# A change to a kernel

A Trainium2 kernel in Tile. Each change is traced through the code before it is run; then its result is given, and at the end why.

## The inputs

From the reference program:

~~~python
D_MODEL = 1024
BATCH = 1
SEQ = 256
DEPTH = 2
CHUNK = 64
Q_BLOCK = 128
D_RNN = 1024
N_RNN_BLOCKS = 8
RNN_BLOCK = D_RNN // N_RNN_BLOCKS
CONV_WIDTH = 4
LRU_C = 8.0
N_HEADS = 16
HEAD_DIM = 64
D_ATTN = N_HEADS * HEAD_DIM
D_FF = 2816
EPS = 1e-6
N_BRANCH = 2
OFF_LRU_X = 0
OFF_LRU_G = OFF_LRU_X + D_RNN
OFF_Q = OFF_LRU_G + D_RNN
OFF_K = OFF_Q + D_ATTN
OFF_V = OFF_K + D_ATTN
OFF_F = OFF_V + D_ATTN
OFF_GATE = OFF_F + N_HEADS
D_IN = OFF_GATE + N_BRANCH * D_MODEL
kernel_name = "hybrid_rglru_fox_macaron_encoder"
_drawn_inputs = setup_inputs
def setup_inputs(seed: int = 0) -> dict:
    key = jax.random.key(seed)
    ks = jax.random.split(key, 24)
    L, D, F = DEPTH, D_MODEL, D_FF
    nrm = lambda k, shape, fan_in: jax.random.normal(k, shape, jnp.float32) * (fan_in ** -0.5)
    gain = lambda k, shape: 1.0 + 0.02 * jax.random.normal(k, shape, jnp.float32)
    small = lambda k, shape: 0.01 * jax.random.normal(k, shape, jnp.float32)
    u = jax.random.uniform(ks[13], (L, D_RNN), jnp.float32, 0.9, 0.999)
    a0 = u ** (1.0 / LRU_C)
    lam = jnp.log(a0) - jnp.log1p(-a0)
    return {
        "x": jax.random.normal(ks[0], (BATCH, SEQ, D), jnp.float32),
        "g_ffn1": gain(ks[1], (L, D)),
        "w_up1": nrm(ks[2], (L, D, 2 * F), D),
        "w_down1": nrm(ks[3], (L, F, D), F),
        "g_mix": gain(ks[4], (L, D)),
        "w_in": nrm(ks[5], (L, D, D_IN), D),
        "b_gate": small(ks[6], (L, N_BRANCH * D)),
        "conv_w": nrm(ks[7], (L, CONV_WIDTH, D_RNN), CONV_WIDTH),
        "conv_b": small(ks[8], (L, D_RNN)),
        "w_a": nrm(ks[9], (L, N_RNN_BLOCKS, RNN_BLOCK, RNN_BLOCK), RNN_BLOCK),
        "b_a": small(ks[10], (L, D_RNN)),
        "w_x": nrm(ks[11], (L, N_RNN_BLOCKS, RNN_BLOCK, RNN_BLOCK), RNN_BLOCK),
        "b_x": small(ks[12], (L, D_RNN)),
        "lam": lam,
        "g_q": gain(ks[14], (L, HEAD_DIM)),
        "g_k": gain(ks[15], (L, HEAD_DIM)),
        "b_forget": jax.random.uniform(ks[16], (L, N_HEADS), jnp.float32, 1.0, 6.0),
        "w_lru_out": nrm(ks[17], (L, D_RNN, D), D_RNN),
        "w_attn_out": nrm(ks[18], (L, D_ATTN, D), D_ATTN),
        "w_o": nrm(ks[19], (L, D, D), D),
        "g_ffn2": gain(ks[20], (L, D)),
        "w_up2": nrm(ks[21], (L, D, 2 * F), D),
        "w_down2": nrm(ks[22], (L, F, D), F),
    }
def setup_inputs(seed=0):
    import zlib
    import numpy as np
    out = dict(_drawn_inputs(seed))
    spreads = {}
    factors = {'g_ffn1': 4.358,
     'g_mix': 5.119,
     'b_gate': 8.0,
     'conv_b': 2.969,
     'b_a': 8.0,
     'b_x': 8.0,
     'g_q': 8.0,
     'g_k': 8.0,
     'g_ffn2': 5.22}
    for name, (base, spread) in spreads.items():
        noise = np.random.default_rng([zlib.crc32(name.encode()), seed]).standard_normal(out[name].shape)
        drawn = base * np.exp(spread * noise) if base else spread * noise
        out[name] = __import__('jax').numpy.asarray(drawn.astype(out[name].dtype))
    for name, factor in factors.items():
        out[name] = (out[name] * factor).astype(out[name].dtype)
    return out
~~~

## The kernel

This version passes the check below. Parts that the changes do not touch are left out, as marked.

~~~python
from contextlib import ExitStack
import concourse.bass as bass
import concourse.tile as tile
from concourse import mybir
from concourse._compat import with_exitstack
from concourse.masks import make_identity
F32 = mybir.dt.float32
F32R = mybir.dt.float32r
U16 = mybir.dt.uint16
AF = mybir.ActivationFunctionType
ALU = mybir.AluOpType
AX = mybir.AxisListType
P = 128
D = 1024
KD = D // P
T = 256
NT = T // P
L = 2
FF = 2816
H = 16
DH = 64
EPS = 1e-6
OFF_LX, OFF_LG, OFF_Q, OFF_K, OFF_V, OFF_F = 0, 1024, 2048, 3072, 4096, 5120
OFF_GA = OFF_F + H
OFF_GB = OFF_GA + D
BIG = 1e30
FMAX = 3.0e38
RING = 6
RAW = 5
NSLOT = 12
NNAT = 4
NTMP = 3
NLIVE = 2
LEAD = 3
SLACK = 2.5
IDLE = 1.6
HSTEP = 3.0
LATE = 1.0
LAT = 0.3
LSIG = 2.6
POW = 2.3
SUMWAIT = 2.0
WARM0 = 10
WARM1 = 8
class Chain:
    def __init__(self, gen, ready, eng, bg, late):
        self.gen, self.ready, self.eng, self.bg, self.late = gen, ready, eng, bg, late
        self.over = False
        self.wait = None
class Rec:
    def __init__(self):
        self.user, self.free = None, False
class Sched:
    def __init__(self):
        self.t = {"p": 0.0, "a": 0.0, "d": 0.0, "g": 0.0}
        self.chains = []
        self.cur = None
        self.split = None
        self.table = "silu"
    @property
    def now(self):
        return self.t["p"]
    def use(self, eng, cost, dep=0.0):
        self.t[eng] = max(self.t[eng], dep, self.now) + cost
        return self.t[eng] + (LAT if eng != "p" else 0.0)
    def func(self, table):
        if table != self.table:
            self.table = table
            self.t["a"] = max(self.t["a"], self.now) + 1.3
    def busy(self, eng):
        return self.t[eng] - self.now
    def add(self, gen, ready=0.0, eng="p", bg=False, late=0.0):
        c = Chain(gen, ready, eng, bg, late)
        self.chains.append(c)
        return c
    def step(self, c, force=False):
        if force and c.wait is not None:
            self.need(c.wait)
        up, self.cur = self.cur, c
        c.wait = None
        try:
            r = next(c.gen)
            if isinstance(r, tuple):
                c.ready, c.eng = r
            else:
                c.wait = r
        except StopIteration:
            c.over = True
            self.chains.remove(c)
        self.cur = up
    def may(self, c):
        if c.wait is not None:
            if not c.wait.over:
                return False
            c.ready, c.wait = self.now - c.late, None
        if c.eng == "p":
            return c.ready + c.late <= self.now
        if c.bg and self.busy(c.eng) > SLACK:
            return False
        return c.ready <= max(self.now, self.t[c.eng]) + 0.05
    def hook(self):
        self.split(LEAD, None)
        for bg in (False, True):
            for c in list(self.chains):
                n = 0
                while c.bg == bg and not c.over and n < 6 and self.may(c):
                    self.step(c)
                    n += 1
        self.split(RING + 1, IDLE)
    def need(self, c):
        while not c.over:
            if c.wait is None:
                self.t["p"] = max(self.now, c.ready if c.eng == "p" else 0.0)
            self.step(c, True)
    def claim(self, ring, n):
        if len(ring) >= n:
            old = ring.pop(0)
            while not old.free:
                assert old.user is not None and old.user is not self.cur
                self.step(old.user, True)
        r = Rec()
        r.user = self.cur
        ring.append(r)
        return r
def act_c(n, ap=0):
    return 0.11 + 0.000833 * n + 0.093 * ap
def dve_c(n):
    return 0.09 + 0.00104 * n
# ... lines 129 to 135 left out
):
    nc = tc.nc
    S = Sched()
    const = ctx.enter_context(tc.tile_pool(name="const", bufs=1))
    raw_p = ctx.enter_context(tc.tile_pool(name="raw", bufs=RAW))
    whi_p = ctx.enter_context(tc.tile_pool(name="whi", bufs=RING))
    wlo_p = ctx.enter_context(tc.tile_pool(name="wlo", bufs=RING))
    slot_p = ctx.enter_context(tc.tile_pool(name="slot", bufs=1))
    nat_p = ctx.enter_context(tc.tile_pool(name="nat", bufs=NNAT))
    tmp_p = ctx.enter_context(tc.tile_pool(name="tmp", bufs=NTMP))
    att_p = ctx.enter_context(tc.tile_pool(name="att", bufs=NLIVE))
    sm_p = ctx.enter_context(tc.tile_pool(name="sm", bufs=2))
    dram = ctx.enter_context(tc.tile_pool(name="dram", bufs=1, space=bass.MemoryType.DRAM))
    ps_x = ctx.enter_context(tc.tile_pool(name="ps_x", bufs=2, space=bass.MemoryType.PSUM))
    ps_y = ctx.enter_context(tc.tile_pool(name="ps_y", bufs=2, space=bass.MemoryType.PSUM))
    ps_z = ctx.enter_context(tc.tile_pool(name="ps_z", bufs=4, space=bass.MemoryType.PSUM))
    cnt = [0]
    def nm(s):
        cnt[0] += 1
        return f"{s}_{cnt[0]}"
    def new(pool, shape, tag, dt=F32):
        return pool.tile(shape, dt, tag=tag, name=nm(tag))
    nat_ring, z_ring, y_ring, x_ring, tmp_ring = [], [], [], [], []
    held = [None]
    def new_nat(n=512):
        r = S.claim(nat_ring, NNAT)
        return new(nat_p, [P, n], "nat"), r
    def new_tmp(shape=None):
        r = S.claim(tmp_ring, NTMP)
        return new(tmp_p, shape or [P, 512], "tmp"), r
    def bank(pool, tag):
        return pool.tile([P, 512], F32, tag=tag, name=nm(tag))
    def ybank():
        r = S.claim(y_ring, 2)
        return bank(ps_y, "y"), r
    def zbank():
        r = S.claim(z_ring, 4)
        return bank(ps_z, "z"), r
    free_slots = list(range(NSLOT))
    def slot(shape, dt=F32):
        i = free_slots.pop(0)
        t = slot_p.tile(shape, dt, tag=f"s{i}", name=nm(f"s{i}"))
        return [t, i]
    def free(s):
        free_slots.append(s[1])
        s[0] = None
    def f32(ap):
        return ap.bitcast(F32)
    def bc(ap, n):
        return ap.unsqueeze(2).to_broadcast([ap.shape[0], ap.shape[1], n])
    hcs = []
    def plan(w, r0, c0, nk, ncol):
        hcs.append((w[r0:r0 + nk * P, c0:c0 + ncol].rearrange("(k p) n -> p k n", p=P), nk, ncol))
    def plan_block(w, c0, ncol=512):
        nk = 1024 // ncol
        for i in range(KD // nk):
            plan(w, i * nk * P, c0, nk, ncol)
    def plan_group(w, c0):
        for hf in range(2):
            plan_block(w, c0 + 512 * hf)
    CH = [(c * 512, min(512, FF - c * 512)) for c in range(6)]
    def plan_down(w, c):
        r0, n = CH[c]
        for hf in range(2):
            for i in range(n // 256):
                plan(w, r0 + 256 * i, hf * 512, 2, 512)
    def plan_ffn(wu, wd):
        for c, (f0, n) in enumerate(CH):
            plan_block(wu, f0, n)
            plan_block(wu, FF + f0, n)
            if c == 5:
                for hf in range(2):
                    for i in range(2):
                        plan(wd, CH[4][0] + 256 * i, hf * 512, 2, 512)
                    plan(wd, CH[5][0], hf * 512, 2, 512)
            elif c:
                plan_down(wd, c - 1)
# ... lines 213 to 229 left out
    NHC = len(hcs)
    raws = {}
    his = {}
    ready = {}
    used = [0] * NHC
    nxt = {"dma": 0, "hi": 0, "lo": 0, "pos": 0}
    def emit_dma(cuts=1):
        i = nxt["dma"]
        if i >= NHC:
            return
        nxt["dma"] += 1
        src, nk, ncol = hcs[i]
        t = new(raw_p, [P, nk, ncol], "raw")
        for c in range(cuts):
            ks = slice(c * nk // cuts, (c + 1) * nk // cuts)
            nc.sync.dma_start(out=t[:, ks], in_=src[:, ks])
        raws[i] = t
    def copy_any(out_, in_, n, dep, fast=False):
        a = max(S.t["a"], dep, S.now) + act_c(n)
        d = max(S.t["d"], dep, S.now) + dve_c(n if not fast else n // 2)
        if d < a:
            nc.vector.tensor_copy(out_, in_)
            S.t["d"] = d
        else:
            nc.scalar.copy(out_, in_)
            S.t["a"] = a
        return min(a, d) + LAT
    def can_hi():
        i = nxt["hi"]
        return i < NHC and i in raws and (i < RING or used[i - RING] == NT)
    def emit_hi():
        i = nxt["hi"]
        nxt["hi"] += 1
        _, nk, ncol = hcs[i]
        hi = new(whi_p, [P, nk, ncol], "whi", F32R)
        nc.scalar.copy(hi, raws[i])
        his[i] = hi, S.use("a", act_c(1024))
    def emit_lo():
        i = nxt["lo"]
        nxt["lo"] += 1
        _, nk, ncol = hcs[i]
        hi, end = his.pop(i)
        lo = new(wlo_p, [P, nk, ncol], "wlo", F32R)
        nc.vector.tensor_tensor(out=lo, in0=raws.pop(i), in1=f32(hi), op=ALU.subtract)
        S.use("d", dve_c(1024), end)
        ready[i] = (hi, lo)
        emit_dma()
    def split(lead, idle):
        if nxt["pos"] < 3:
            lead = 1
        if can_hi() and nxt["hi"] - nxt["pos"] <= lead and (idle is None or S.busy("a") < idle):
            emit_hi()
        i = nxt["lo"]
        if i in his and nxt["lo"] - nxt["pos"] <= lead and his[i][1] <= max(S.now, S.t["d"]) + 0.05 and (
                idle is None or S.busy("d") < idle):
            emit_lo()
    S.split = split
    def first_split(xT, gcol):
        _, nk, ncol = hcs[0]
        raw = raws.pop(0)
        hi, lo = new(whi_p, [P, nk, ncol], "whi", F32R), new(wlo_p, [P, nk, ncol], "wlo", F32R)
        ps, rz = zbank()
        quad(xn[:, 0, :512], ps)
        t, rt = new_tmp([P, 4, P])
        for c in range(2):
# ... lines 295 to 303 left out
        rz.free = rt.free = True
        ready[0] = (hi, lo)
        nxt["hi"] = nxt["lo"] = 1
        emit_dma()
    def get_hc(i):
        while nxt["lo"] <= i:
            if nxt["hi"] == nxt["lo"]:
                assert can_hi()
                emit_hi()
            emit_lo()
        nxt["pos"] = max(nxt["pos"], i)
        return ready[i]
    def visit(i, acc, lhs, k0, tok, first, last, fin=None):
        hi, lo = get_hc(i)
        _, nk, ncol = hcs[i]
        ts = slice(tok * P, tok * P + P)
        for kk in range(nk):
            st, sp = first and kk == 0, last and kk == nk - 1
            nc.tensor.matmul(acc, lhsT=lhs(0, k0 + kk)[:, ts], rhs=hi[:, kk, :], start=st, stop=False)
            nc.tensor.matmul(acc, lhsT=lhs(0, k0 + kk)[:, ts], rhs=lo[:, kk, :], start=False, stop=False)
            nc.tensor.matmul(acc, lhsT=lhs(1, k0 + kk)[:, ts], rhs=hi[:, kk, :], start=False, stop=sp)
            S.use("p", 3 * (ncol / 2400.0 + 0.0027))
            if kk == nk - 1:
                used[i] += 1
                if used[i] == NT:
                    ready.pop(i)
                if fin is not None:
                    fin()
            if kk * ncol % 512 == 0:
                S.hook()
    hpos = [0]
    def take(n):
        i = hpos[0]
        hpos[0] += n
        return i
    def block(lhs, evac, pool, ncol=512, norm=None, mixed=False):
# ... lines 340 to 346 left out
        for tok, i in order:
# ... lines 348 to 351 left out
            def fin():
                held[0] = r
                r.free = evac(tok, acc) is None
            if norm is not None:
                norm.before(tok, i * nk)
            visit(i0 + i, acc, lhs, i * nk, tok, i == 0, i == n - 1, fin if i == n - 1 else None)
    ident = const.tile([P, P], F32, name="ident")
    upper = const.tile([P, P], F32, name="upper")
    ones = const.tile([P, P], F32, name="ones")
    posm = const.tile([P, 2 * P], F32, name="posm")
    sgn = const.tile([P, 1], F32, name="sgn")
    twin = const.tile([2 * H, H], F32, name="twin")
    mhalf = const.tile([P, 8], F32, name="mhalf")
    lft = const.tile([P, NT, P], F32, name="lft")
    NROW = 90
    rows_s = slot([NROW, L, P])
    rows = rows_s[0]
    cols = const.tile([P, L, NROW], F32, name="cols")
    gqm = const.tile([P, L], F32, name="gqm")
    g1row = const.tile([KD, P], F32, name="g1row")
    g1col = const.tile([P, KD], F32, name="g1col")
    bfb = const.tile([P, L, H], F32, name="bfb")
    xn = const.tile([P, NT, D], F32, name="xn")
    ssq = const.tile([P, NT, 2], F32, name="ssq")
    msum = const.tile([P, NT], F32, name="msum")
    rstd = const.tile([P, NT], F32, name="rstd")
    R_G1, R_GM, R_G2, R_CW, R_CB, R_BA, R_BX, R_LAM, R_GQ, R_GK = 0, 8, 16, 24, 56, 64, 72, 80, 88, 89
    def load_rows(l):
        for r0, src in ((R_G1, g_ffn1), (R_GM, g_mix), (R_G2, g_ffn2), (R_CB, conv_b),
                        (R_BA, b_a), (R_BX, b_x), (R_LAM, lam)):
            nc.gpsimd.dma_start(out=rows[r0:r0 + KD, l, :], in_=src[l].rearrange("(k p) -> k p", p=P))
        nc.gpsimd.dma_start(out=rows[R_CW:R_CW + 32, l, :], in_=conv_w[l].rearrange("w (k p) -> (w k) p", p=P))
        for r0, src in ((R_GQ, g_q), (R_GK, g_k)):
            for e in range(2):
                nc.gpsimd.dma_start(out=rows[r0:r0 + 1, l, e * DH:(e + 1) * DH], in_=src[l:l + 1, :])
        nc.gpsimd.dma_start(out=bfb[:, l, :], in_=b_forget[l].partition_broadcast(P))
    def load_x(tok, hf):
        nc.sync.dma_start(out=xn[:, tok, hf * 512:(hf + 1) * 512],
                          in_=x_in[0, tok * P:(tok + 1) * P, hf * 512:(hf + 1) * 512])
    def quad(src, dst_ps, n=4):
        for j in range(n):
            nc.tensor.transpose(dst_ps[:, j * P:(j + 1) * P], src[:, j * P:(j + 1) * P], ident)
        S.use("p", 0.112 * n)
    def k4(ps, n=4):
        return ps.rearrange("p (k t) -> p k t", k=4)[:, :n, :]
    def scale_any(out_, in_, scale, n, fast=False):
        a = max(S.t["a"], S.now) + act_c(n, 1)
        d = max(S.t["d"], S.now) + dve_c(n if not fast else n // 2)
        if d < a:
            nc.vector.tensor_scalar(out=out_, in0=in_, scalar1=scale, scalar2=None, op0=ALU.mult)
            S.t["d"] = d
        else:
            nc.scalar.activation(out_, in_, AF.Copy, scale=scale)
            S.t["a"] = a
        return min(a, d) + LAT
    def split_seg(t, hi, lo, n=512):
        yield S.now, "a"
        nc.scalar.copy(hi, t)
        yield S.use("a", act_c(n)), "d"
        nc.vector.tensor_tensor(out=lo, in0=t, in1=f32(hi), op=ALU.subtract)
        S.use("d", dve_c(n))
    def turn(t, rt, tmp, dst, dep):
        m = tmp.shape[1]
        n = m * P
        yield dep, "a"
        flat = tmp.rearrange("p m t -> p (m t)")
        end = copy_any(flat.bitcast(U16).rearrange("p (e n) -> p e n", e=2),
                       t.bitcast(U16).rearrange("p (n e) -> p e n", e=2), 2 * n, dep)
        t16 = t.bitcast(U16).rearrange("p (m t) -> p m t", t=P)
        nc.sync.dma_start_transpose(out=t16, in_=flat.bitcast(U16))
        yield end + 6.0, "a"
        end = copy_any(dst.bitcast(U16).rearrange("p m (t e) -> p e m t", e=2), t16.rearrange("p (e m) t -> p e m t", e=2),
                       2 * n, S.now)
        rt.free = True
        yield end, "a"
    def xT_chain(tok, hf, gcol, xT, dep):
        xs = xn[:, tok, hf * 512:(hf + 1) * 512]
        yield dep, "p"
        ps, rz = zbank()
        quad(xs, ps)
        yield S.now, "d"
        t, rt = new_tmp([P, 4, P])
        nc.vector.tensor_tensor(out=t, in0=k4(ps), in1=bc(gcol[:, hf * 4:hf * 4 + 4], P), op=ALU.mult)
        rz.free = True
        ks, ts = slice(hf * 4, hf * 4 + 4), slice(tok * P, (tok + 1) * P)
        yield S.use("d", dve_c(512)), "a"
        yield from split_seg(t, xT[0][0][:, ks, ts], xT[1][0][:, ks, ts])
        rt.free = True
    def sum_chain(tok, hf, dep):
# ... lines 441 to 444 left out
        rj.free = True
# ... lines 446 to 453 left out
    def new_xT():
        return [slot([P, KD, T], F32R), slot([P, KD, T], F32R)]
    def pair(t):
        hi, lo = t[0][0], t[1][0]
        return lambda e, k: (lo if e else hi)[:, k, :]
    class Norm:
        def __init__(self, gcol):
            self.gcol, self.xT, self.done, self.sums = gcol, None, {}, {}
        def start(self, tok, hf, dep):
            if self.xT is None:
                self.xT = new_xT()
            self.done[tok, hf] = S.add(xT_chain(tok, hf, self.gcol, self.xT, dep), dep)
            self.sums[tok, hf] = S.add(sum_chain(tok, hf, dep + SUMWAIT), dep + SUMWAIT, "a")
        def lhs(self):
            return pair(self.xT)
        def before(self, tok, k):
            S.need(self.done[tok, k // 4])
        def scaled(self, tok):
            for hf in range(2):
                S.need(self.sums[tok, hf])
        def release(self):
            for s_ in self.xT:
                free(s_)
    def x_update(tok, hf, acc, alpha, nxn):
        xs = xn[:, tok, hf * 512:(hf + 1) * 512]
        nc.vector.scalar_tensor_tensor(out=xs, in0=acc, scalar=alpha, in1=xs, op0=ALU.mult, op1=ALU.add)
        dep = S.use("d", dve_c(512))
        if nxn is None:
            nc.sync.dma_start(out=out[0, tok * P:(tok + 1) * P, hf * 512:(hf + 1) * 512], in_=xs)
        else:
            nxn.start(tok, hf, dep)
    def rs(tok):
        return rstd[:, tok:tok + 1]
    def xbank():
        r = S.claim(x_ring, 2)
        return bank(ps_x, "x"), r
    def ffn(nrm, nxn, mixed=0):
# ... lines 491 to 494 left out
        def h_chain(c, tok, h, rh, dep):
            m = CH[c][1] // P
            hd, rd = new_tmp([P, m, P])
            yield from turn(h, rh, hd, hd, dep)
            ts = slice(tok * P, (tok + 1) * P)
            yield from split_seg(hd, hT[c][0][:, 0, :m, ts], hT[c][0][:, 1, :m, ts], m * P)
            rd.free = True
        def down(c, tok, hf, i0, last):
            m = CH[c][1] // 256
            if (tok, hf) not in dacc:
                dacc[tok, hf] = bank(ps_x, "x") if tok == 0 else bank(ps_y, "y")
            S.need(hch[c, tok])
            src = lambda e, k, h=hT[c][0]: h[:, e, k, :]
            for i in range(m):
                fin = None
                if last and i == m - 1:
                    fin = lambda: x_update(tok, hf, dacc[tok, hf], 0.5, nxn)
                visit(i0 + i, dacc[tok, hf], src, 2 * i, tok, c == 0 and i == 0, last and i == m - 1, fin)
        for c, (f0, n) in enumerate(CH):
            hT[c] = slot([P, 2, 4, T], F32R)
            s = {}
            def ev_g(tok, acc):
                nrm.scaled(tok)
                s[tok] = new_nat(n)
                S.func("silu")
                nc.scalar.activation(s[tok][0], acc, AF.Silu, scale=rs(tok))
                S.use("a", act_c(n, 1))
            def ev_u(tok, acc):
                h, rh = s[tok]
                nc.vector.scalar_tensor_tensor(out=h, in0=acc, scalar=rs(tok), in1=h, op0=ALU.mult, op1=ALU.mult)
                dep = S.use("d", dve_c(n), S.t["a"])
                hch[c, tok] = rh.user = S.add(h_chain(c, tok, h, rh, dep), dep)
            block(lhs, ev_g, xbank if c < mixed else zbank, n, nrm if c == 0 else None, c < mixed)
            block(lhs, ev_u, zbank, n)
            if 0 < c < 5:
                for hf in range(2):
# ... lines 531 to 541 left out
    ones_d = [dram.tile([P, 2, KD // 2, T], F32, name=f"ones_d{hf}") for hf in range(2)]
    def quarters(w):
        return [(e, slice(r, r + 32), slice(r ^ 32, (r ^ 32) + 32)) for e, r in ((0, 64 + 32 * w), (1, 32 * w))]
    def ones_chain():
        for hf in range(2):
            t = slot([P, 2, KD // 2, T])
            for w in range(2):
                for e, one, _ in quarters(w):
# ... lines 550 to 557 left out
    def load_fw(l):
        r, rr = new_tmp([P, KD, H])
        nc.sync.dma_start(out=r, in_=w_in[l, :, OFF_F:OFF_F + H].rearrange("(k p) n -> p k n", p=P))
        w = const.tile([P, KD, 2 * H], F32R, tag="fw", name=nm("fw"))
        fw[l] = w
        yield S.now + 8.0, "a"
        nc.scalar.copy(w[:, :, :H], r)
        yield S.use("a", 0.4), "d"
        nc.vector.tensor_tensor(out=w[:, :, H:], in0=r, in1=f32(w[:, :, :H]), op=ALU.subtract)
        S.use("d", 0.3)
        rr.free = True
    def logsig(dst, src, n):
        e = new(sm_p, [P, n], "ls_e")
        z = new(sm_p, [P, n], "ls_z")
        z2 = new(sm_p, [P, n], "ls_z2")
        p = new(sm_p, [P, n], "ls_p")
        v = nc.vector
        v.scalar_tensor_tensor(out=e, in0=src, scalar=-1.0, in1=src, op0=ALU.mult, op1=ALU.min)
# ... lines 576 to 590 left out
    def mix(l, nrm):
        lhs = nrm.lhs()
        col = lambda r, n=1: cols[:, l, r:r + n]
        done = lambda c: c.over
        wax = slot([P, 2, KD, P])
        nc.sync.dma_start(out=wax[0][:, 0], in_=w_a[l].rearrange("n c d -> c n d"))
        nc.sync.dma_start(out=wax[0][:, 1], in_=w_x[l].rearrange("n c d -> c n d"))
        xr = slot([P, KD, T])
        ri = [slot([P, KD, T]), slot([P, KD, T])]
        conv_c = []
        def lx_chain(hf, tok, nat, dep):
            tmp, rt = new_tmp([P, 4, P])
            yield from turn(nat[0], nat[1], tmp, ri[0][0][:, hf * 4:hf * 4 + 4, tok * P:(tok + 1) * P], dep)
            rt.free = True
        def conv_chain(hf, parts):
# ... lines 606 to 618 left out
        for hf in range(2):
            def ev_lx(tok, acc):
                nrm.scaled(tok)
                nat = new_nat()
                dep = scale_any(nat[0], acc, rs(tok), 512)
                nat[1].user = lxn[tok] = S.add(lx_chain(hf, tok, nat, dep), dep, "a")
                if tok == NT - 1:
                    conv_c.append(S.add(conv_chain(hf, (lxn[0], lxn[1])), dep, "a"))
            block(lhs, ev_lx, xbank, 512, nrm if hf == 0 else None)
        lf = new(sm_p, [P, NT, H], "lf")
        def f_chain():
            fps, rz = zbank()
            for k in range(KD):
                for e in range(2):
                    nc.tensor.matmul(fps[:2 * H, :T], lhsT=fw[l][:, k, :], rhs=lhs(e, k),
                                     start=(k == 0 and e == 0), stop=(k == KD - 1 and e == 1))
            yield S.use("p", 1.8), "d"
            fT, rf = new_tmp([2 * H, T])
            end = copy_any(fT, fps[:2 * H, :T], T, S.now)
            rz.free = True
            yield end, "p"
            fps, rz = zbank()
            for tok in range(NT):
                nc.tensor.matmul(fps[:, tok * H:(tok + 1) * H], lhsT=fT[:, tok * P:(tok + 1) * P], rhs=twin,
# ... lines 643 to 650 left out
        ghT = [None, None]
        gT = slot([P, KD, T])
        cl = new(sm_p, [P, KD], "cl")
        ncl = new(sm_p, [P, KD], "ncl")
        cum = att_p.tile([P, T], F32, tag="cum", name=nm("cum"), bufs=1)
        todo = []
        late = [None]
        def cum_chain(lfs):
            for g in range(4):
                nc.vector.tensor_copy(lft[:, :, g * 32:g * 32 + H], lfs.rearrange("p (t n) -> p t n", n=H))
            yield S.use("d", 0.4), "p"
            ps, rz = zbank()
            nc.tensor.matmul(ps[:, 0:P], lhsT=lft[:, 0, :], rhs=upper, start=True, stop=True)
            nc.tensor.matmul(ps[:, P:T], lhsT=lft[:, 0, :], rhs=ones, start=True, stop=False)
            nc.tensor.matmul(ps[:, P:T], lhsT=lft[:, 1, :], rhs=upper, start=False, stop=True)
            yield S.use("p", 0.75), "a"
            nc.scalar.activation(cum, ps[:, :T], AF.Copy, scale=sgn)
            S.use("a", act_c(T, 1))
            rz.free = True
        def lru_chain():
            for n in range(KD):
                if n % 4 == 0:
                    yield conv_c[n // 4]
                    yield S.t["d"], "p"
                ps, rz = zbank()
                ps = ps.rearrange("p (g t) -> p g t", g=2)
                for g in range(2):
# ... lines 678 to 685 left out
            free(wax)
            th = slot([P, KD, T])
            r, i_, t_ = ri[0][0], ri[1][0], th[0]
            yield S.now, "d"
            ll = new(sm_p, [P, KD], "ll")
            yield from logsig(ll, col(R_LAM, KD), KD)
            nc.vector.tensor_scalar(out=cl, in0=ll, scalar1=-8.0, scalar2=None, op0=ALU.mult)
            nc.vector.tensor_scalar(out=ncl, in0=ll, scalar1=8.0, scalar2=None, op0=ALU.mult)
            lfs = new(sm_p, [P, NT * H], "lfs")
            yield f_c
            yield from logsig(lfs, lf.rearrange("p t n -> p (t n)"), NT * H)
            late[0] = S.add(cum_chain(lfs), S.t["d"], "d")
            for n in range(KD):
# ... lines 699 to 713 left out
            yield S.t["d"], "a"
            for hf in range(2):
                ks = slice(hf * 4, hf * 4 + 4)
                S.func("sqrt")
                nc.scalar.activation(t_[:, ks], t_[:, ks], AF.Sqrt)
                S.use("a", act_c(1024))
            free(xr)
            s_end = S.t["a"]
            while len(todo) < 2 * NT:
                yield S.now + 0.5, "p"
            for c in todo:
                yield c
            for hf in range(2):
                yield S.now, "a"
                ks = slice(hf * 4, hf * 4 + 4)
                S.func("gelu")
                nc.scalar.activation(gT[0][:, ks], gT[0][:, ks], AF.Gelu_apprx_tanh)
                S.use("a", act_c(1024))
            tables[0] = True
            for hf in range(2):
                ks = slice(hf * 4, hf * 4 + 4)
                yield s_end, "d"
                nc.vector.tensor_tensor(out=i_[:, ks], in0=i_[:, ks], in1=t_[:, ks], op=ALU.mult)
                yield S.use("d", dve_c(1024)), "d"
                for n in range(hf * 4, hf * 4 + 4):
                    nc.vector.tensor_tensor_scan(t_[:, n, :], r[:, n, :], i_[:, n, :], 0.0, ALU.mult, ALU.add)
                    yield S.use("d", 0.34), "d"
                yield S.t["a"], "d"
                nc.vector.tensor_tensor(out=gT[0][:, ks], in0=gT[0][:, ks], in1=t_[:, ks], op=ALU.mult)
                S.use("d", dve_c(1024))
            free(ri[0])
            free(ri[1])
            free(th)
            ghT[0], ghT[1] = slot([P, KD, T], F32R), slot([P, KD, T], F32R)
            for hf in range(2):
                ks = slice(hf * 4, hf * 4 + 4)
                yield from split_seg(gT[0][:, ks], ghT[0][0][:, ks], ghT[1][0][:, ks], 1024)
            free(gT)
        tables = [False]
        f_c = S.add(f_chain(), S.now, "p")
        lru = S.add(lru_chain(), S.now, "p", True)
        def gT_chain(tok, hf, nat, dep):
            tmp, rt = new_tmp([P, 4, P])
            yield from turn(nat[0], nat[1], tmp, gT[0][:, hf * 4:hf * 4 + 4, tok * P:(tok + 1) * P], dep)
            rt.free = True
        for hf in range(2):
            def ev_lg(tok, acc):
                nat = new_nat()
                dep = scale_any(nat[0], acc, rs(tok), 512)
                nat[1].user = S.add(gT_chain(tok, hf, nat, dep), dep, "a")
                todo.append(nat[1].user)
            block(lhs, ev_lg, xbank)
        gates = []
        def gate_blocks(gi):
            g = slot([P, NT, D])
            gates.append(g)
            for hf in range(2):
                c0 = gi * D + hf * 512
                bg, rb = new_tmp()
                nc.sync.dma_start(out=bg, in_=b_gate[l, c0:c0 + 512].partition_broadcast(P))
                def ev_gate(tok, acc):
                    nc.vector.scalar_tensor_tensor(out=g[0][:, tok, hf * 512:(hf + 1) * 512], in0=acc, scalar=rs(tok),
                                                   in1=bg, op0=ALU.mult, op1=ALU.add)
                    S.use("d", dve_c(512))
                    rb.free = tok == NT - 1
                block(lhs, ev_gate, xbank)
        gate_blocks(0)
        V = slot([P, NT, D])
        for hf in range(2):
            def ev_v(tok, acc):
                scale_any(V[0][:, tok, hf * 512:(hf + 1) * 512], acc, rs(tok), 512)
            block(lhs, ev_v, xbank)
        qk = {}
        qk_c = {0: [], 1: []}
        def qk_chain(w, hf, tok, acc, r, sq, dep):
            yield dep, "d"
            rq = sm_p.tile([P, 8], F32, tag="rq", name=nm("rq"), bufs=4)
            nc.vector.tensor_reduce(out=rq, in_=sq[0].rearrange("p (h d) -> p h d", d=DH), axis=AX.X, op=ALU.add)
            sq[1].free = True
            nc.vector.tensor_scalar(out=rq, in0=rq, scalar1=1.0 / DH, scalar2=EPS, op0=ALU.mult, op1=ALU.add)
            d = S.use("d", dve_c(512) + 0.1)
            nc.gpsimd.tensor_tensor(out=rq, in0=rq, in1=mhalf, op=ALU.pow)
            yield d + POW, "d"
            nat = new_nat()
            h3 = lambda t: t.rearrange("p (h d) -> p h d", d=DH)
            nc.vector.scalar_tensor_tensor(out=h3(nat[0]), in0=h3(acc), scalar=rs(tok), in1=bc(rq, DH), op0=ALU.mult,
                                           op1=ALU.mult)
            r.free = True
            yield S.use("d", dve_c(512)), "p"
            ps, rz = zbank()
            quad(nat[0], ps)
            nat[1].free = True
            gcol = gqm[:, l:l + 1] if w == 0 else col(R_GK)
            for e in range(2):
                yield S.now, "d"
                b = slice(e * DH, e * DH + DH)
                scale_any(qk[w, hf][0][b, e, :, tok * P:(tok + 1) * P], k4(ps)[b], gcol[b], 512)
            rz.free = True
        def new_qk(w, hf):
            t = qk[w, hf] = slot([P, 2, KD // 2, T])
            for e, one, _ in quarters(w):
                nc.gpsimd.dma_start(out=t[0][one, e], in_=ones_d[hf][one, e])
        def bias_chain(hf):
            end = 0.0
            for w in range(2):
                for e, _, acc in quarters(w):
                    yield S.now, "d"
                    n = KD // 2
                    end = copy_any(qk[w, hf][0][acc, e], cum[acc].unsqueeze(1).to_broadcast([32, n, T]), n * T, S.now, True)
            yield end + LATE, "p"
        OT = {}
        obank = {}
        ot_c = []
        def ot_chain(q, ps, ry):
            if q % 2 == 0:
                OT[q // 2] = slot([P, 2, 4, T], F32R)
            o = OT[q // 2][0]
            ks = slice(q % 2 * 2, q % 2 * 2 + 2)
            yield from split_seg(ps.rearrange("p (j t) -> p j t", j=2), o[:, 0, ks], o[:, 1, ks])
            ry.free = True
        pv_c = {}
        def pair_chain(j):
            hf, jj = j // 4, j % 4
            yield S.now, "p"
            ps, rz = [], []
            for e in range(2):
                p_, r_ = zbank()
                ps.append(p_)
                rz.append(r_)
                for qb in range(2):
                    nk = (qb + 1) * P
                    nc.tensor.matmul(p_[:, qb * P:qb * P + nk], lhsT=qk[0, hf][0][:, e, jj, qb * P:(qb + 1) * P],
                                     rhs=qk[1, hf][0][:, e, jj, :nk], start=True, stop=True)
                S.use("p", 0.66)
            if jj == 3:
                for w in range(2):
                    free(qk[w, hf])
            pr = new(att_p, [P, 2, 3 * P], "pr")
            mn = new(sm_p, [P, 4], "mn")
            sums = new(sm_p, [P, 4], "sums")
            part = lambda e, qb: (slice(qb * P, (2 * qb + 1) * P), slice(2 * e + qb, 2 * e + qb + 1))
            rdy = []
            for e in range(2):
                for qb in range(2):
                    yield S.now, "d"
                    nk = (qb + 1) * P
                    o, c = part(e, qb)
                    nc.vector.tensor_tensor_reduce(out=pr[:, e, o], in0=ps[e][:, o], in1=posm[:, 2 * P - nk:], scale=1.0,
                                                   scalar=FMAX, op0=ALU.add, op1=ALU.min, accum_out=mn[:, c])
                    rdy.append(S.use("d", dve_c(nk) + 0.1))
                rz[e].free = True
            for e in range(2):
                for qb in range(2):
                    yield rdy[2 * e + qb], "a"
                    o, c = part(e, qb)
                    S.func("exp")
                    nc.scalar.activation(pr[:, e, o], pr[:, e, o], AF.Exp, bias=mn[:, c], scale=-1.0,
                                         accum_out=sums[:, c])
                    S.use("a", act_c((qb + 1) * P, 2))
            yield S.t["a"] + LAT, "d"
            rd = new(sm_p, [P, 4], "rd")
            nc.vector.reciprocal(rd, sums)
            S.use("d", 0.1)
            end = 0.0
            for e in range(2):
                for qb in range(2):
                    o, c = part(e, qb)
                    end = max(end, scale_any(pr[:, e, o], pr[:, e, o], rd[:, c], (qb + 1) * P, True))
            yield end, "p"
            pz = []
            for e in range(2):
                pz.append(zbank())
                quad(pr[:, e], pz[e][0], 3)
            if j >= 2:
                yield pv_c[j - 2]
            pt = new(att_p, [P, 2, 3 * P], "pt")
            end = 0.0
            for e in range(2):
                yield S.now, "a"
                end = max(end, copy_any(pt[:, e], pz[e][0][:, :3 * P], 3 * P, S.now))
                pz[e][1].free = True
            pv_c[j] = S.add(pv_chain(j, pt), end, "p", True, LATE)
        def pv_chain(j, pt):
            if j:
                yield pv_c[j - 1]
            q = j // 2
            if q not in obank:
                obank[q] = ybank()
            o = obank[q][0].rearrange("p (j t) -> p j t", j=2)[:, j % 2, :]
            for kb in range(2):
                for e in range(2):
                    vh = slice((2 * j + e) * DH, (2 * j + e + 1) * DH)
                    nc.tensor.matmul(o[e * DH:(e + 1) * DH, kb * P:], lhsT=V[0][:, kb, vh], rhs=pt[:, e, 2 * kb * P:(2 + kb) * P],
                                     start=kb == 0, stop=kb == 1)
            S.use("p", 1.0)
            if j % 2 == 1:
                c = S.add(ot_chain(q, *obank[q]), S.now, "a")
                obank[q][1].user = c
                ot_c.append(c)
        def att_chain():
            while not tables[0]:
                if lru.over:
                    break
                yield S.now + 0.5, "p"
            yield late[0]
            live = []
            for j in range(H // 2):
                for c in qk_c[j // 4]:
                    yield c
                if j % 4 == 0:
                    yield S.add(bias_chain(j // 4), S.now, "d")
                if len(live) >= NLIVE:
                    yield live.pop(0)
                live.append(S.add(pair_chain(j), S.now, "p", True, LATE))
                yield S.now + HSTEP, "p"
            for c in live:
                yield c
            yield pv_c[H // 2 - 1]
        att = None
        for hf in range(2):
            for w in range(2):
                new_qk(w, hf)
                def ev_qk(tok, acc):
                    r = held[0]
                    sq = new_tmp()
                    nc.scalar.activation(sq[0], acc, AF.Square, scale=rs(tok))
                    dep = S.use("a", act_c(512, 1))
                    c = S.add(qk_chain(w, hf, tok, acc, r, sq, dep), dep, "d", False, LATE)
                    r.user = sq[1].user = c
                    S.step(c)
                    qk_c[hf].append(c)
                    return c
                block(lhs, ev_qk, ybank if w > hf else xbank)
            if hf == 0:
                att = S.add(att_chain(), S.now, "p", True)
        gate_blocks(1)
        nrm.release()
        def open_gates(gi):
            for tok in range(NT):
                S.func("sigmoid")
                nc.scalar.activation(gates[gi][0][:, tok, :], gates[gi][0][:, tok, :], AF.Sigmoid)
                S.use("a", act_c(1024))
        open_gates(0)
        gA, gB = gates[0][0], gates[1][0]
        S.need(lru)
        for hf in range(2):
            def ev_lo(tok, acc):
                sl = gA[:, tok, hf * 512:(hf + 1) * 512]
                nc.vector.tensor_tensor(out=sl, in0=acc, in1=sl, op=ALU.mult)
                S.use("d", dve_c(512))
            block(pair(ghT), ev_lo, xbank)
        free(ghT[0])
        free(ghT[1])
        S.need(att)
        for c in ot_c:
            S.need(c)
        free(V)
        open_gates(1)
        mT = [slot([P, KD, T], F32R), slot([P, KD, T], F32R)]
        m_c = {0: [], 1: []}
        def m_chain(tok, hf, m, dep):
            yield dep, "p"
            ps, rz = zbank()
            quad(m, ps)
            ks, ts = slice(hf * 4, hf * 4 + 4), slice(tok * P, (tok + 1) * P)
            yield from split_seg(k4(ps), mT[0][0][:, ks, ts], mT[1][0][:, ks, ts])
            rz.free = True
        for hf in range(2):
            def ev_ao(tok, acc):
                sl = slice(hf * 512, (hf + 1) * 512)
                m = gB[:, tok, sl]
                nc.vector.tensor_tensor(out=m, in0=acc, in1=m, op=ALU.mult)
                S.use("d", dve_c(512))
                nc.vector.tensor_tensor(out=m, in0=m, in1=gA[:, tok, sl], op=ALU.add)
                dep = S.use("d", dve_c(512))
                m_c[tok].append(S.add(m_chain(tok, hf, m, dep), dep))
            block(lambda e, k: OT[k // 4][0][:, e, k % 4, :], ev_ao, xbank)
        free(OT[0])
        free(OT[1])
        return mT, gates, m_c
    def mix_out(mT, gates, m_c, nxn):
        lhs = pair(mT)
        for hf in range(2):
            i0 = take(4)
            for tok in range(NT):
                acc = bank(ps_x, "x")
                for i in range(4):
                    if hf == 0 and i % 2 == 0:
                        S.need(m_c[tok][i // 2])
                    visit(i0 + i, acc, lhs, 2 * i, tok, i == 0, i == 3,
                          (lambda: x_update(tok, hf, acc, 1.0, nxn)) if i == 3 else None)
        for s_ in mT + gates:
            free(s_)
    def consts():
        nc.vector.memset(mhalf, -0.5)
        nc.gpsimd.memset(ones, 1.0)
        nc.gpsimd.affine_select(out=upper, in_=ones, pattern=[[1, P]], compare_op=ALU.is_ge, fill=0.0,
                                base=0, channel_multiplier=-1)
        nc.gpsimd.memset(posm, 0.0)
        nc.gpsimd.affine_select(out=posm[:, P:], in_=posm[:, P:], pattern=[[-1, P]], compare_op=ALU.is_ge, fill=BIG,
                                base=0, channel_multiplier=1)
        nc.gpsimd.memset(lft, 0.0)
        for q in range(4):
            nc.gpsimd.memset(sgn[32 * q:32 * q + 32], -1.0 if q % 2 else 1.0)
        nc.vector.tensor_tensor(out=twin, in0=ident[:2 * H, 0:H], in1=ident[:2 * H, H:2 * H], op=ALU.add)
    def rows_chain():
        yield 20.0, "p"
        for l in range(L):
            load_rows(l)
        yield S.now + 70.0, "p"
        for l in range(L):
            ps, rz = zbank()
            nc.tensor.transpose(ps[:, :NROW], rows[:, l, :], ident[:NROW, :NROW])
            yield S.use("p", 0.12), "d"
            nc.vector.tensor_copy(cols[:, l, :], ps[:, :NROW])
            nc.vector.tensor_scalar(out=gqm[:, l:l + 1], in0=cols[:, l, R_GQ:R_GQ + 1], scalar1=-(DH ** -0.5),
                                    scalar2=None, op0=ALU.mult)
            S.use("d", 0.3)
            rz.free = True
        free(rows_s)
        yield from ones_chain()
        yield from load_fw(0)
    def program():
        nc.scalar.dma_start(out=g1row, in_=g_ffn1[0].rearrange("(k p) -> k p", p=P))
        make_identity(nc, ident)
        load_x(0, 0)
        emit_dma(2)
        load_x(1, 0)
        emit_dma()
        load_x(0, 1)
        load_x(1, 1)
        for _ in range(RAW - 2):
            emit_dma()
        def warm(n):
            for _ in range(n):
                nc.tensor.transpose(wps[:, :P], ident, ident)
        wps = bank(ps_x, "x")
        warm(WARM0)
        ps, rz = zbank()
        nc.tensor.transpose(ps[:, :KD], g1row, ident[:KD, :KD])
        nc.vector.tensor_copy(g1col, ps[:, :KD])
        rz.free = True
# ... lines 1056 to 1070 left out
        for l in range(L):
            nx = Norm(cols[:, l, R_GM:R_GM + KD])
            if l:
                S.add(load_fw(l), S.now, "a")
            ffn(nrm, nx, 1 if l == 0 else 0)
            if l == 0:
                S.need(rows_c)
            nrm, nx = nx, Norm(cols[:, l, R_G2:R_G2 + KD])
            mix_out(*mix(l, nrm), nx)
            nrm = nx
            nx = Norm(cols[:, l + 1, R_G1:R_G1 + KD]) if l + 1 < L else None
            ffn(nrm, nx)
            nrm = nx
    with tc.manual_schedule():
        program()
_INS = ['x', 'g_ffn1', 'w_up1', 'w_down1', 'g_mix', 'w_in', 'b_gate', 'conv_w', 'conv_b', 'w_a', 'b_a', 'w_x',
        'b_x', 'lam', 'g_q', 'g_k', 'b_forget', 'w_lru_out', 'w_attn_out', 'w_o', 'g_ffn2', 'w_up2', 'w_down2']
_OUTS = [((1, 256, 1024), 'float32')]
def kernel(**inputs):
    import numpy as _np
    import concourse.bacc as _bacc
    import concourse.tile as _tile
    from concourse import mybir as _mybir
    from concourse.bass_utils import run_bass_kernel_spmd as _run
    nc = _bacc.Bacc("TRN2", target_bir_lowering=False, num_devices=1)
    arrays, args = {}, []
    for name in _INS:
        a = _np.ascontiguousarray(inputs[name])
        arrays[f"in_{name}_dram"] = a
        args.append(nc.dram_tensor(f"in_{name}_dram", a.shape, _mybir.dt.from_np(a.dtype), kind="ExternalInput").ap())
    for i, (shape, dtype) in enumerate(_OUTS):
        dt = _mybir.dt.from_np(_np.dtype(dtype))
        args.append(nc.dram_tensor(f"out_{i}_dram", shape, dt, kind="ExternalOutput").ap())
# ... lines 1104 to 1108 left out
~~~

## The check

Each version is built for the chip and then run in the instruction-level simulator with its race detector on. The run must end, and the outputs must be finite and agree with the reference within bounds. A version can fail by a data race, a semaphore race, a deadlock, NaN or inf, wrong values, a read of memory that it has not written, or a refusal by the build. The simulator fills memory that was never written with NaN and refuses most reads of bytes that still belong to an earlier tile. Tile gives a tile its slot at its first write; tiles of one tag take their slots in the order in which the code first writes them, while other ready work may be reordered; a deadlock over slots is found when the kernel is built.

## Change 1, to the kernel above

~~~diff
--- before.py
+++ after.py
@@ -848,7 +848,12 @@
             if jj == 3:
                 for w in range(2):
                     free(qk[w, hf])
-            pr = new(att_p, [P, 2, 3 * P], "pr")
+            home = None
+            if j > 3 and j % 2:
+                home = slot([P, 2, 2, 3 * P])
+                pr, pt = home[0][:, 0], home[0][:, 1]
+            else:
+                pr, pt = new(att_p, [P, 2, 3 * P], "pr"), None
             mn = new(sm_p, [P, 4], "mn")
             sums = new(sm_p, [P, 4], "sums")
             part = lambda e, qb: (slice(qb * P, (2 * qb + 1) * P), slice(2 * e + qb, 2 * e + qb + 1))
@@ -879,21 +884,16 @@
                 for qb in range(2):
                     o, c = part(e, qb)
                     end = max(end, scale_any(pr[:, e, o], pr[:, e, o], rd[:, c], (qb + 1) * P, True))
-            yield end, "p"
-            pz = []
-            for e in range(2):
-                pz.append(zbank())
-                quad(pr[:, e], pz[e][0], 3)
-            if j >= 2:
-                yield pv_c[j - 2]
-            pt = new(att_p, [P, 2, 3 * P], "pt")
-            end = 0.0
-            for e in range(2):
-                yield S.now, "a"
-                end = max(end, copy_any(pt[:, e], pz[e][0][:, :3 * P], 3 * P, S.now))
-                pz[e][1].free = True
-            pv_c[j] = S.add(pv_chain(j, pt), end, "p", True, LATE)
-        def pv_chain(j, pt):
+            if pt is None:
+                if j >= 2:
+                    yield pv_c[j - 2]
+                pt = new(att_p, [P, 2, 3 * P], "pt")
+            rp = Rec()
+            b6 = lambda t: t.rearrange("p e (m t) -> p (e m) t", t=P)
+            yield from turn(pr.rearrange("p e n -> p (e n)"), rp, b6(pt), b6(pt), end)
+            end = S.cur.ready
+            pv_c[j] = S.add(pv_chain(j, pt, home), end, "p", True, LATE)
+        def pv_chain(j, pt, home):
             if j:
                 yield pv_c[j - 1]
             q = j // 2
@@ -906,6 +906,8 @@
                     nc.tensor.matmul(o[e * DH:(e + 1) * DH, kb * P:], lhsT=V[0][:, kb, vh], rhs=pt[:, e, 2 * kb * P:(2 + kb) * P],
                                      start=kb == 0, stop=kb == 1)
             S.use("p", 1.0)
+            if home is not None:
+                free(home)
             if j % 2 == 1:
                 c = S.add(ot_chain(q, *obank[q]), S.now, "a")
                 obank[q][1].user = c
@@ -922,7 +924,7 @@
                     yield c
                 if j % 4 == 0:
                     yield S.add(bias_chain(j // 4), S.now, "d")
-                if len(live) >= NLIVE:
+                while len(live) >= (NLIVE if j < 4 else 2 * NLIVE):
                     yield live.pop(0)
                 live.append(S.add(pair_chain(j), S.now, "p", True, LATE))
                 yield S.now + HSTEP, "p"
~~~

### Trace

1. The diff, hunk by hunk.
 - Hunk 1: for `j > 3 and j % 2` (5 and 7), `pr` and `pt` become halves of one `slot([P, 2, 2, 3 * P])`. Other j keep tag "pr" of `att_p`.
 - Hunk 2: the PE transposes through two z banks go. `turn` runs instead: a halfword copy into `pt`, a DMA transpose back into `pr`, and a copy into `pt`. `yield pv_c[j - 2]` and the "pt" tile remain only where `pt is None`.
 - Hunk 3: `pv_chain` takes `home` and frees it after its matmuls.
 - Hunk 4: the live limit stays 2 for j < 4 and becomes 4 from j = 4.

2. Is the new `turn` call right in shape? `t` is [P, 768], and `tmp` and `dst` are `b6(pt)`, [P, 6, 128], so m = 6 and n = 768. The first copy fills `flat` as 2 planes of 768 halfwords: low halves in columns 0..767, high halves in 768..1535. `t16` is [P, 12, 128], and block e*6 + m receives the transpose of plane e, block m. The last copy puts plane e, block m, column t at halfword e of `dst[:, m, t]`. Block m = 3e + i is the transpose of `pr[:, e, i*P:(i+1)*P]`, as the removed `quad(pr[:, e], pz[e][0], 3)` gave. Shape and values agree.

3. Is every byte written before it is read? `part(e, 0)` is columns 0..127 and `part(e, 1)` is 128..383, so the four reductions cover all 768 columns of `pr`. The first copy covers all of `flat`. The last copy overwrites `pt` after the DMA read it, an order Tile tracks. No NaN fill is reached here.

4. Is the transpose legal? It uses 2-byte elements, 128 partitions and an SBUF destination. In `home` the halves start at 0 and 3072 bytes, both multiples of 32. It is issued from `nc.sync`, as are the other visible transposes, so there is one stream. The Trainium skill's DMA page warns of silent corruption only between two streams. This closes.

5. Does `end = S.cur.ready` hold the right time? `turn` ends with `yield end, "a"`, `step` stores that in `c.ready`, and on resumption `self.cur` is the pair chain. `rp` is set free by `turn` and never claimed. This closes.

6. Does the slot supply suffice? `home` is 1536*4 = 6144 bytes, below the 8192 of [P, KD, T], so no tag grows. At j = 5, with lru finished, the holders are xT 2, gates up to 2, V 1, `qk[.,1]` 2, OT[0] 1 and ghT 2: at most 10, and `home` makes 11. OT[1] is taken only after `free(home)` of pair 5, so it makes 11 again. At j = 7 the two qk slots are freed by `if jj == 3` before `home` is taken. If lru still held `ri`, `th` and `gT` the list could be empty, but attention starts after `tables[0] = True` and only a short tail of lru remains, so by j = 5 this is unlikely. `free(home)` follows the last matmul. The supply closes on likely timing rather than on a line.

7. Who guarantees that "pr" has a free buffer? `att_p` has `bufs=NLIVE` = 2. By hand: at j = 2, live is [0, 1], so pair 0 is awaited. At j = 3 pair 1 is awaited, giving live [2, 3]. At j = 4 the limit is 4 and the length is 2, so nothing is awaited and pair 4 starts with 2 and 3 perhaps still running. Tag "pr" is taken by 0, 1, 2, 3, 4, 6, so `pr` of 4 needs the buffer of 2, and `pr` of 6 needs that of 3. The old `if len(live) >= NLIVE` made pair 2 end before pair 4 began. That wait is gone.

8. Does another wait replace it? Before pair 4 come `qk_c[1]` and `bias_chain(1)`; neither waits for pair 2. `yield pv_c[j - 2]` comes after the first write of `pr`, too late to help. `S.claim` drives users of z banks only, and `pr` has no ring.

9. Would pair 2 be unfinished then? By the code's own model a pair costs about 1 for `LATE`, 2 to 3 for the reductions, 2 to 3 for the exponentials, 1.5 for the scales, 1.5 for the first copy, 6.0 in `yield end + 6.0, "a"`, and 1.5 for the last copy: about 15 to 16. With two live, starts fall near 0, 3, 15 and 18. Then `HSTEP` and the bias chain put pair 4 near 25 and its first write near 27. Pair 2's last copy falls near 29 to 30. The order inverts unless `qk_c[1]` finishes late.

10. What does the inversion do? Under `tc.manual_schedule()` the emission order appears to be the issue order, which is why `claim` emits an old user's work before taking its buffer. The first write of pair 4 is `nc.vector.tensor_tensor_reduce(out=pr[:, e, o], ...)`. It waits for the release of pair 2's `pr`, whose last reader is the closing `copy_any` in `turn`, emitted later. If that copy goes to VectorE it stands behind the waiting reduction, and the VectorE queue is strict FIFO: a cycle. On ScalarE it can stand behind an exponential of pair 4, or behind other work that needs VectorE. Only a ScalarE copy with nothing dependent ahead escapes.

11. Pair 6: j = 6 awaits only pair 2, so live becomes [3, 4, 5, 6], and `pr` of 6 needs pair 3's buffer. This is the same exposure again. "mn", "sums" and "rd" have bufs 2 as well, so pair 6 needs pair 4's exponentials and scales emitted; that is likelier to hold.

12. Is `pv_c[4]` defined when pair 6 reads it? It is set only at the end of pair 4, whose `turn` takes about 9, while pair 6 may follow by 6. A missing key would end the build by a Python error. Contention may stretch pair 6 enough, so this is possible and not certain.

13. If `S.need(att)` drives j >= 4, `step(..., True)` runs the pairs one after another and neither fault appears. But two qk blocks, gate blocks and output blocks run hooks before that point, so pairs 4 to 6 probably interleave there.

14. The transform, coverage and slot sizes are sound. The faults lie in the lifted live limit: the "pr" buffers of pairs 2 and 3 are reclaimed by pairs 4 and 6 without the wait that ordered their last readers. The missing key ranks second. All depends on modelled timing, and `block` and `lru_chain` are partly left out. The likeliest outcome is a slot deadlock found at the build.

Verdict before the run: it deadlocks (chance of passing: 34 in 100).

### Result

The version deadlocked.

~~~text
DeadlockException: Deadlock detected!
Tile pr_637_3344 (needed by I-3347, InstCustomDveAnt from kernel.py::866) is waiting for a slot of tag 'pr' of pool 'att' (bufs=2); all of that tag's slots are held by pr_610_3200, pr_618_3245.
If the tiles on a line above must be live at the same time, raise bufs= for their tag or give some of them another tag.
  line 1106, in kernel: with _tile.TileContext(nc) as tc:
~~~

## Trying a fix

Step 7 found this: `pr_637_3344`, first written by I-3347, the reduction at line 866, finds both `bufs=2` slots held by `pr_610_3200` and `pr_618_3245`. A ring must drive the old pair. `mn`, `sums`, `rd` need one too, and the `pv_c` keys of step 12 need waits.

~~~diff
--- before.py
+++ after.py
@@ -832,5 +832,6 @@
             yield from split_seg(ps.rearrange("p (j t) -> p j t", j=2), o[:, 0, ks], o[:, 1, ks])
             ry.free = True
-        pv_c = {}
+        pv_c, pairs = {}, {}
+        pr_ring, sm_ring = [], []
         def pair_chain(j):
             hf, jj = j // 4, j % 4
@@ -850,4 +851,6 @@
                     free(qk[w, hf])
             home = None
+            rm = S.claim(sm_ring, 2)
+            rp = Rec() if j > 3 and j % 2 else S.claim(pr_ring, NLIVE)
             if j > 3 and j % 2:
                 home = slot([P, 2, 2, 3 * P])
@@ -885,12 +888,15 @@
                     o, c = part(e, qb)
                     end = max(end, scale_any(pr[:, e, o], pr[:, e, o], rd[:, c], (qb + 1) * P, True))
+            rm.free = True
             if pt is None:
                 if j >= 2:
+                    yield pairs[j - 2]
                     yield pv_c[j - 2]
                 pt = new(att_p, [P, 2, 3 * P], "pt")
-            rp = Rec()
             b6 = lambda t: t.rearrange("p e (m t) -> p (e m) t", t=P)
             yield from turn(pr.rearrange("p e n -> p (e n)"), rp, b6(pt), b6(pt), end)
             end = S.cur.ready
+            if j:
+                yield pairs[j - 1]
             pv_c[j] = S.add(pv_chain(j, pt, home), end, "p", True, LATE)
         def pv_chain(j, pt, home):
@@ -927,5 +933,6 @@
                 while len(live) >= (NLIVE if j < 4 else 2 * NLIVE):
                     yield live.pop(0)
-                live.append(S.add(pair_chain(j), S.now, "p", True, LATE))
+                pairs[j] = S.add(pair_chain(j), S.now, "p", True, LATE)
+                live.append(pairs[j])
                 yield S.now + HSTEP, "p"
             for c in live:
~~~

Each claim emits the old pair's last reads before the new tile's first write: through `turn` for `pr`, through the scales for the small tiles. The added yields set every `pv_c` key before use and point only to earlier pairs. No memory is added. What remains is slot supply: a late `lru_chain` could still empty `free_slots` when `home` is taken, and partly printed chains may nest badly. Neither seems likely. Chance of passing: 77 in 100.

The patched version passed the check.

The run confirms that with both rings and the added waits the build ends and the outputs agree; the patched version was not run on a chip. The patch cures the fault and keeps the longer live limit and `home`. It gives up some overlap: a pair's reductions are emitted only after the scales of the pair two before it, those of pair 4 only after pair 2's last copy in `turn`, and those of pair 6 only after pair 3's. The small-tile ring and the `pairs` waits were not tested alone, so neither is shown to be needed. `home = slot(...)` still takes a free slot without a wait.

## Why change 1 failed

A holder gives its slot up only after its last access, so with two slots the first write of a third tile has to come after the last access to one of the two that hold them. The rule comes from the code and the message. Before the change, `if len(live) >= NLIVE` made pair 2 end before pair 4 was added. Which pairs the message means, and which queued access closes the cycle, are likely readings, because it prints neither.

On a chip. The build stops while the instructions are being ordered, so no program exists and nothing reaches a chip.

The trace in hindsight. The forecast was right, by the right cause. Steps 7 and 10 decided it. Step 9 is false in its sum: "about 15 to 16"; its own items add to 15.5 to 17.5. The inversion does not depend on this. Step 8 is false where it says that `S.claim` drives users of z banks only: `new_nat`, `new_tmp`, `ybank` and `xbank` call it too; its conclusion holds, because `pr` has no ring in the failing version.

The missing key of step 12 did not occur in the failing build: the message points at the line `with _tile.TileContext(nc) as tc:`, whose exit does the scheduling, so `program()` had likely run to its end without a Python error. In the patched version the waits on `pairs[j - 2]` and `pairs[j - 1]` rule that fault out.

Steps 9 and 13 rest on modelled timing, with `block` and `lru_chain` partly left out.

To carry over. When a change raises the number of live chains but leaves a tag at n buffers, list which chains still take that tag in the order of their first writes. For each one, check that the accesses to the tile n places earlier in that list are emitted before its first write, or that none of them stands in a queue behind that write or behind work that depends on it.
